# A change to a kernel

A Trainium2 kernel in Tile. Each change is traced through the code before it is run; then its result is given, and at the end why.

## The inputs

From the reference program:

~~~python
D_MODEL = 2048
BATCH = 1
SEQ = 1024
DEPTH = 1
D_MIX = D_MODEL
SB_HEADS = 8
SB_HEAD_DIM = 128
SB_WIDTH = SB_HEADS * SB_HEAD_DIM
DF_HEADS = 8
DF_QK_DIM = 64
DF_V_DIM = 2 * DF_QK_DIM
DF_WIDTH = DF_HEADS * DF_V_DIM
ROPE_DIM = DF_QK_DIM // 4
ROPE_THETA = 500000.0
PLE_DIM = 256
Q_BLOCK = 128
NORM_EPS = 1e-6
SUBLN_EPS = 1e-5
LAMBDA_STD = 0.1
IN_SIZES = (SB_WIDTH, SB_WIDTH, SB_WIDTH, SB_WIDTH,
            DF_HEADS * 2 * DF_QK_DIM, DF_HEADS * 2 * DF_QK_DIM,
            DF_WIDTH, DF_WIDTH)
IN_COLS = sum(IN_SIZES)
kernel_name = "hybrid_stickbreak_diffattn_ple"
_drawn_inputs = setup_inputs
def setup_inputs(seed: int = 0) -> dict:
    key = jax.random.key(seed)
    ks = jax.random.split(key, 16)
    f32 = jnp.float32
    nrm = lambda k, shape, scale: jax.random.normal(k, shape, f32) * scale
    return {
        "x": nrm(ks[0], (BATCH, SEQ, D_MODEL), 1.0),
        "p": nrm(ks[1], (DEPTH, BATCH, SEQ, PLE_DIM), 1.0),
        "norm_mix_g": 1.0 + nrm(ks[2], (DEPTH, D_MODEL), 0.02),
        "w_in": nrm(ks[3], (DEPTH, D_MODEL, IN_COLS), D_MODEL ** -0.5),
        "lambda_q1": nrm(ks[4], (DEPTH, DF_QK_DIM), LAMBDA_STD),
        "lambda_k1": nrm(ks[5], (DEPTH, DF_QK_DIM), LAMBDA_STD),
        "lambda_q2": nrm(ks[6], (DEPTH, DF_QK_DIM), LAMBDA_STD),
        "lambda_k2": nrm(ks[7], (DEPTH, DF_QK_DIM), LAMBDA_STD),
        "subln_g": 1.0 + nrm(ks[8], (DEPTH, DF_V_DIM), 0.02),
        "w_out": nrm(ks[9], (DEPTH, D_MIX, D_MODEL), D_MIX ** -0.5),
        "norm_ple_g": 1.0 + nrm(ks[10], (DEPTH, D_MODEL), 0.02),
        "w_ple_gate": nrm(ks[11], (DEPTH, D_MODEL, D_MODEL), D_MODEL ** -0.5),
        "w_ple_proj": nrm(ks[12], (DEPTH, PLE_DIM, D_MODEL), PLE_DIM ** -0.5),
        "norm_final_g": 1.0 + nrm(ks[13], (D_MODEL,), 0.02),
    }
def setup_inputs(seed=0):
    import zlib
    import numpy as np
    out = dict(_drawn_inputs(seed))
    spreads = {}
    factors = {'norm_mix_g': 3.93,
     'lambda_k1': 6.312,
     'lambda_q2': 6.707,
     'subln_g': 69.371,
     'norm_ple_g': 200.0,
     'norm_final_g': 21.283,
     'p': 3.172,
     'w_ple_gate': 4.517,
     'w_ple_proj': 3.175}
    for name, (base, spread) in spreads.items():
        noise = np.random.default_rng([zlib.crc32(name.encode()), seed]).standard_normal(out[name].shape)
        drawn = base * np.exp(spread * noise) if base else spread * noise
        out[name] = __import__('jax').numpy.asarray(drawn.astype(out[name].dtype))
    for name, factor in factors.items():
        out[name] = (out[name] * factor).astype(out[name].dtype)
    return out
~~~

## The kernel

This version passes the check below. Lines that stand in the diff are not repeated here, as marked.

~~~python
import math
from contextlib import ExitStack
import numpy as np
import concourse.bass as bass
import concourse.tile as tile
from concourse import mybir
from concourse import bacc as _bacc
from concourse.bass_utils import run_bass_kernel_spmd
F32 = mybir.dt.float32
F32R = mybir.dt.float32r
BF16 = mybir.dt.bfloat16
AF = mybir.ActivationFunctionType
ALU = mybir.AluOpType
AX = mybir.AxisListType
P = 128
D = 2048
S = 1024
HALF = 512
NK = D // P
H = 8
SB_SCALE = 128.0 ** -0.5
DF_SCALE = 64.0 ** -0.5
EPS = 1e-6
SUB_EPS = 1e-5
LAM0 = 0.8 - 0.6 * math.exp(0.0)
NEG = -1.0e30
def build(nc, tc, ap):
    with ExitStack() as ctx:
        _body(ctx, nc, tc, ap)
def _body(ctx, nc, tc, ap):
# ... lines 31 to 364 stand in the diff
    a["gvec"] = c(np.stack([g.reshape(NK, P).T for g in (norm_mix_g[0], norm_ple_g[0], norm_final_g)], axis=1))
    a["subg"] = c(subln_g.reshape(P, 1))
    a["lamv"] = c(np.broadcast_to(np.stack([lambda_q1[0], lambda_k1[0], lambda_q2[0], lambda_k2[0]])[None], (P, 4, 64)))
    a["ident"] = np.eye(P, dtype=np.float32)
    bf = mybir.dt.np(BF16)
    a["identb"] = np.eye(P, dtype=np.float32).astype(bf)
    i = np.arange(P)
    m = np.zeros((P, 2, P), np.float32)
    m[:, 0, :] = np.where(i[None, :] > i[:, None], 0.0, NEG)
    m[:, 1, :] = np.where(i[None, :] >= i[:, None], 0.0, NEG)
    a["masks"] = m.astype(bf)
    pos = np.arange(S - 1, -1, -1, dtype=np.float32)
    inv = (np.float32(500000.0) ** (-np.arange(0, 16, 2, dtype=np.float32) / np.float32(16))).astype(np.float32)
    ang = (pos[:, None] * inv[None, :]).astype(np.float32)
    co, si = np.cos(ang).T, np.sin(ang).T
    rope = np.zeros((2, P, S), np.float32)
    rope[0] = 1.0
    for b in (0, 64):
        rope[0, b:b + 8] = co
# ... lines 384 to 390 stand in the diff
    nc = _bacc.Bacc("TRN2", target_bir_lowering=False, num_devices=1)
    aps = {k: nc.dram_tensor(k, v.shape, mybir.dt.from_np(v.dtype), kind="ExternalInput").ap() for k, v in arrays.items()}
    aps["out"] = nc.dram_tensor("out_0_dram", (D, S), F32, kind="ExternalOutput").ap()
    with tile.TileContext(nc) as tc:
        build(nc, tc, aps)
    if not nc.is_finalized():
        nc.finalize()
    r = run_bass_kernel_spmd(nc, [arrays], core_ids=[0])
    o = np.asarray(r.results[0]["out_0_dram"]).reshape(D, S)
    return np.ascontiguousarray(o[:, ::-1].T)[None]
~~~

## The check

Each version is built for the chip and then run in the instruction-level simulator with its race detector on. The run must end, and the outputs must be finite and agree with the reference within bounds. A version can fail by a data race, a semaphore race, a deadlock, NaN or inf, wrong values, a read of memory that it has not written, or a refusal by the build. The simulator fills memory that was never written with NaN and refuses most reads of bytes that still belong to an earlier tile. Tile gives a tile its slot at its first write; tiles of one tag take their slots in the order in which the code first writes them, while other ready work may be reordered; a deadlock over slots is found when the kernel is built.

## Change 1, to the kernel above

~~~diff
--- before.py
+++ after.py
@@ -31,334 +31,406 @@
     PSUM = bass.MemoryType.PSUM
     const = ctx.enter_context(tc.tile_pool(name="const", bufs=1))
     xp = ctx.enter_context(tc.tile_pool(name="xp", bufs=1))
-    wp = ctx.enter_context(tc.tile_pool(name="wp", bufs=3))
-    ev = ctx.enter_context(tc.tile_pool(name="ev", bufs=2))
-    pp = ctx.enter_context(tc.tile_pool(name="pp", bufs=2, space=PSUM))
+    wp = ctx.enter_context(tc.tile_pool(name="wp", bufs=2))
+    ev = ctx.enter_context(tc.tile_pool(name="ev", bufs=1))
+    pp = ctx.enter_context(tc.tile_pool(name="pp", bufs=1, space=PSUM))
     dram = ctx.enter_context(tc.tile_pool(name="dram", bufs=1, space=bass.MemoryType.DRAM))
+    V, G, A, T = nc.vector, nc.gpsimd, nc.scalar, nc.tensor
     def cload(name, shape, dt=F32):
         t = const.tile(shape, dt, name=name, tag=name)
         nc.sync.dma_start(t, ap[name])
         return t
+    lastw = [None]
+    def load(dst, src):
+        if lastw[0] is None:
+            return nc.sync.dma_start(dst, src)
+        with tc.issue_after(lastw[0].ins):
+            return nc.sync.dma_start(dst, src)
+    def f32t(name, n=HALF):
+        return ev.tile([P, n], F32, name=name, tag="f32", bufs=4)
     gvec = cload("gvec", [P, 3, NK])
     subg_raw = cload("subg", [P, 1])
     ident = cload("ident", [P, P])
     identb = cload("identb", [P, P], BF16)
     masks = cload("masks", [P, 2, P], BF16)
-    onesd = const.tile([P, P], F32, name="onesd", tag="onesd")
-    nc.gpsimd.memset(onesd, 1.0 / D)
-    onesh = const.tile([P, P], F32, name="onesh", tag="onesh")
-    nc.gpsimd.memset(onesh, 1.0 / P)
+    ones = const.tile([P, P], F32, name="ones", tag="ones")
+    G.memset(ones, 1.0 / P)
     eps6 = const.tile([P, 1], F32, name="eps6", tag="eps6")
-    nc.gpsimd.memset(eps6, EPS)
+    G.memset(eps6, EPS)
     eps5 = const.tile([P, 1], F32, name="eps5", tag="eps5")
-    nc.gpsimd.memset(eps5, SUB_EPS)
+    G.memset(eps5, SUB_EPS)
     subg = const.tile([P, 1], F32, name="subg2", tag="subg2")
-    nc.vector.tensor_scalar(subg, subg_raw, 1.0 - LAM0, None, op0=ALU.mult)
-    lamv = cload("lamv", [P, 4, 64])
-    lprod = const.tile([P, 2, 64], F32, name="lprod", tag="lprod")
-    nc.vector.tensor_tensor(lprod, lamv[:, 0::2, :], lamv[:, 1::2, :], op=ALU.mult)
+    V.tensor_scalar(subg, subg_raw, 1.0 - LAM0, None, op0=ALU.mult)
+    lamv = f32t("lamv").rearrange("p (a b) -> p a b", a=8)[:, 0:4, :]
+    nc.sync.dma_start(lamv, ap["lamv"])
+    lprod = f32t("lprod").rearrange("p (a b) -> p a b", a=8)[:, 0:2, :]
+    V.tensor_tensor(lprod, lamv[:, 0::2, :], lamv[:, 1::2, :], op=ALU.mult)
     lsum = const.tile([P, 2], F32, name="lsum", tag="lsum")
-    nc.vector.reduce_sum(lsum, lprod, axis=AX.X)
-    nc.scalar.activation(lsum, lsum, AF.Exp)
+    V.reduce_sum(lsum, lprod, axis=AX.X)
+    A.activation(lsum, lsum, AF.Exp)
     lam = const.tile([P, 1], F32, name="lam", tag="lam")
-    nc.vector.tensor_tensor(lam, lsum[:, 0:1], lsum[:, 1:2], op=ALU.subtract)
-    nc.vector.tensor_scalar(lam, lam, LAM0, None, op0=ALU.add)
-    def rstd_from(ms, eps_t, eps, out, n):
-        nc.scalar.activation(out, ms, AF.Ln, bias=eps_t[:, 0:1])
-        nc.scalar.activation(out, out, AF.Exp, scale=-0.5)
-        t = ev.tile([P, n], F32, name="nt", tag="f32")
-        nc.gpsimd.tensor_tensor(t, out, out, op=ALU.mult)
-        nc.vector.scalar_tensor_tensor(t, ms, eps, t, op0=ALU.add, op1=ALU.mult)
-        nc.vector.tensor_scalar(t, t, -0.5, 1.5, op0=ALU.mult, op1=ALU.add)
-        nc.gpsimd.tensor_tensor(out, out, t, op=ALU.mult)
+    V.tensor_tensor(lam, lsum[:, 0:1], lsum[:, 1:2], op=ALU.subtract)
+    V.tensor_scalar(lam, lam, LAM0, None, op0=ALU.add)
+    def rstd_from(ms, scale, eps_t, eps, out, n):
+        A.activation(out, ms, AF.Ln, bias=eps_t[:, 0:1], scale=scale)
+        A.activation(out, out, AF.Exp, scale=-0.5)
+        t = f32t("nt", n)
+        G.tensor_tensor(t, out, out, op=ALU.mult)
+        V.scalar_tensor_tensor(t, ms, eps / scale, t, op0=ALU.add, op1=ALU.mult)
+        V.tensor_scalar(t, t, -0.5 * scale, 1.5, op0=ALU.mult, op1=ALU.add)
+        G.tensor_tensor(out, out, t, op=ALU.mult)
     class SumSq:
-        def __init__(self, n):
-            self.acc = ev.tile([P, HALF], F32, name=f"ssq{n}", tag="ssq", bufs=1)
+        def __init__(self):
+            self.acc = ev.tile([P, HALF], F32, name="ssq", tag="ssq")
             self.first = True
         def add(self, t):
             if self.first:
-                nc.scalar.activation(self.acc, t, AF.Square)
+                A.activation(self.acc, t, AF.Square)
                 self.first = False
             else:
-                s = ev.tile([P, HALF], F32, name="sq", tag="f32")
-                nc.scalar.activation(s, t, AF.Square)
-                nc.gpsimd.tensor_tensor(self.acc, self.acc, s, op=ALU.add)
+                s = f32t("sq")
+                A.activation(s, t, AF.Square)
+                G.tensor_tensor(self.acc, self.acc, s, op=ALU.add)
         def rstd(self, tag):
-            ps = pp.tile([P, HALF], F32, name="ssps", tag="t")
-            nc.tensor.matmul(ps, onesd, self.acc, start=True, stop=True)
-            out = ev.tile([P, HALF], F32, name="rstd", tag=tag, bufs=1)
-            rstd_from(ps, eps6, EPS, out, HALF)
+            ps = pp.tile([P, HALF], F32, name="ssps", tag="tp")
+            T.matmul(ps, ones, self.acc, start=True, stop=True)
+            out = f32t("rstd2") if tag is None else ev.tile([P, HALF], F32, name="rstd", tag=tag)
+            rstd_from(ps, 1.0 / NK, eps6, EPS, out, HALF)
             return out
-    def split_scaled(kt, src, gcol):
-        h = xp.tile([P, HALF], F32R, name=f"xh{kt}", tag=f"xh{kt}")
-        l = xp.tile([P, HALF], F32R, name=f"xl{kt}", tag=f"xl{kt}")
-        if gcol is None:
-            nc.scalar.copy(h, src)
-            nc.vector.tensor_tensor(l, src, h.bitcast(F32), op=ALU.subtract)
-        else:
-            nc.scalar.activation(h, src, AF.Copy, scale=gcol)
-            nc.vector.scalar_tensor_tensor(l, src, gcol, h.bitcast(F32), op0=ALU.mult, op1=ALU.subtract)
+    PROD = ((0, 0), (2, 2), (5, 5), (4, 4), (3, 3), (6, 1), (1, 6))
+    def x_forms(pool, j, raw, g1=None, g2=None):
+        f0 = raw.rearrange("p a (b n) -> p (a b) n", b=2)
+        if g1 is not None:
+            V.tensor_scalar(raw[:, 0, :], raw[:, 0, :], g1, None, op0=ALU.mult)
+            V.tensor_scalar(raw[:, 1, :], raw[:, 1, :], g2, None, op0=ALU.mult)
+        f1 = pool.tile([P, 4, 256], F32, name="f1", tag="st")
+        G.tensor_tensor(f1[:, 0, :], f0[:, 0, :], f0[:, 2, :], op=ALU.add)
+        G.tensor_tensor(f1[:, 1, :], f0[:, 0, :], f0[:, 1, :], op=ALU.subtract)
+        V.tensor_tensor(f1[:, 2, :], f1[:, 0, :], f0[:, 1, :], op=ALU.subtract)
+        V.tensor_tensor(f1[:, 3, :], f0[:, 3, :], f1[:, 2, :], op=ALU.subtract)
+        h = xp.tile([P, 7, 256], F32R, name=f"xh{j}", tag=f"xh{j}")
+        l = xp.tile([P, 7, 256], F32R, name=f"xl{j}", tag=f"xl{j}")
+        A.copy(h[:, 0:3, :], f0[:, 1:4, :])
+        V.tensor_tensor(l[:, 0:3, :], f0[:, 1:4, :], h[:, 0:3, :].bitcast(F32), op=ALU.subtract)
+        A.copy(h[:, 3:7, :], f1)
+        V.tensor_tensor(l[:, 3:7, :], f1, h[:, 3:7, :].bitcast(F32), op=ALU.subtract)
         return h, l
-    def unit(wsrc, X):
-        acc = [pp.tile([P, HALF], F32, name=f"acc{c}", tag="acc") for c in range(2)]
-        for pc in range(4):
-            raw = wp.tile([P, 2, 2, 2, P], F32, name="wraw", tag="wraw")
-            nc.sync.dma_start(raw, wsrc[pc])
-            hi = wp.tile([P, 2, 2, 2, P], F32R, name="whi", tag="whi")
-            lo = wp.tile([P, 2, 2, 2, P], F32R, name="wlo", tag="wlo")
-            nc.scalar.copy(hi, raw)
-            nc.vector.tensor_tensor(lo, raw, hi.bitcast(F32), op=ALU.subtract)
-            for k2 in range(2):
-                for kh in range(2):
-                    xh, xl = X[pc * 2 + k2 + 8 * kh]
-                    first = pc == 0 and k2 == 0 and kh == 0
-                    last = pc == 3 and k2 == 1 and kh == 1
-                    for c in range(2):
-                        nc.tensor.matmul(acc[c], hi[:, k2, kh, c, :], xh, start=first, stop=False)
-                        nc.tensor.matmul(acc[c], hi[:, k2, kh, c, :], xl, start=False, stop=False)
-                        nc.tensor.matmul(acc[c], lo[:, k2, kh, c, :], xh, start=False, stop=last)
-        return acc
+    def unit(wsrc, X, emit, filler=None, a0b=1):
+        acc = [pp.tile([P, 2, 256], F32, name=f"acc{i}", tag=f"acc{i}", bufs=a0b if i == 0 else 1) for i in range(4)]
+        for j in range(8):
+            w = wp.tile([P, 8, P], F32, name="w", tag="w", bufs=3)
+            lastw[0] = nc.sync.dma_start(w[:, 0:4, :], wsrc[j])
+            G.tensor_tensor(w[:, 4:6, :], w[:, 0, None, :].broadcast_to([P, 2, P]), w[:, 1:3, :], op=ALU.subtract)
+            G.tensor_tensor(w[:, 6, :], w[:, 1, :], w[:, 5, :], op=ALU.subtract)
+            G.tensor_tensor(w[:, 7, :], w[:, 6, :], w[:, 3, :], op=ALU.subtract)
+            wh = wp.tile([P, 7, P], F32R, name="wh", tag="wh")
+            wl = wp.tile([P, 7, P], F32R, name="wl", tag="wl")
+            A.copy(wh, w[:, 1:8, :])
+            V.tensor_tensor(wl, w[:, 1:8, :], wh.bitcast(F32), op=ALU.subtract)
+            xh, xl = X[j]
+            for n, (xi, wi) in enumerate(PROD):
+                o = acc[n // 2][:, n % 2, :]
+                st = j == 0 and n % 2 == 0
+                sp = j == 7
+                T.matmul(o, wh[:, wi, :], xh[:, xi, :], start=st, stop=False, skip_group_check=True)
+                T.matmul(o, wh[:, wi, :], xl[:, xi, :], start=False, stop=False, skip_group_check=True)
+                T.matmul(o, wl[:, wi, :], xh[:, xi, :], start=False, stop=sp, skip_group_check=True)
+            if filler is not None:
+                filler()
+        p1, p2 = acc[0][:, 0, :], acc[0][:, 1, :]
+        p6, p7 = acc[1][:, 0, :], acc[1][:, 1, :]
+        p5, p3 = acc[2][:, 0, :], acc[2][:, 1, :]
+        p4 = acc[3][:, 0, :]
+        f0 = f32t("f0")
+        f1 = f32t("f1")
+        u2 = ev.tile([P, 256], F32, name="u2", tag="u2")
+        u3 = ev.tile([P, 256], F32, name="u3", tag="u3")
+        with tc.high_priority():
+            A.copy(u2, p1)
+            V.tensor_tensor(f0[:, 256:], u2, p2, op=ALU.add)
+            V.tensor_tensor(u2, u2, p6, op=ALU.add)
+            V.tensor_tensor(u3, u2, p7, op=ALU.add)
+            V.tensor_tensor(u2, u2, p5, op=ALU.add)
+            V.tensor_tensor(f1[:, 256:], u2, p3, op=ALU.add)
+            V.tensor_tensor(f1[:, 0:256], u3, p5, op=ALU.add)
+            V.tensor_tensor(f0[:, 0:256], u3, p4, op=ALU.subtract)
+        emit(f0, f1)
     mixed_d = dram.tile([2, NK, P, HALF], F32, name="mixed_d", tag="mixed_d")
     k_d = dram.tile([2 * H, 2, P, HALF], F32R, name="k_d", tag="k_d")
     v_d = dram.tile([2 * H, 2, P, HALF], F32R, name="v_d", tag="v_d")
-    with tc.tile_pool(name="at", bufs=2) as at:
+    def attention(at, half, hd, qh, ql, K, VV, sg, steps):
+        sb = hd < H
+        nkey = HALF * len(K)
+        nb = nkey // P
+        def scores(r0, rb):
+            z = pp.tile([P, S], F32, name="z", tag="z")
+            rs = slice(rb * P, rb * P + P)
+            for ki, (kh_, kl_) in enumerate(K):
+                c0 = min(rb * P, HALF - 256) if ki == 0 else 0
+                o = z[:, ki * HALF + c0:(ki + 1) * HALF]
+                T.matmul(o, qh[r0, rs], kh_[r0, c0:], start=True, stop=False)
+                T.matmul(o, qh[r0, rs], kl_[r0, c0:], start=False, stop=False)
+                T.matmul(o, ql[r0, rs], kh_[r0, c0:], start=False, stop=(ki == 1))
+                if ki == 0:
+                    T.matmul(z[:, rs], identb, masks[:, 0 if sb else 1, :], start=False, stop=True)
+            return z
+        for pr in range(2):
+            ws = []
+            for rb in (2 * pr, 2 * pr + 1):
+                off = rb * P
+                vw = slice(off, nkey)
+                if sb:
+                    z = scores(slice(0, P), rb)
+                    pt = at.tile([P, S], F32, name="pt", tag="bt", bufs=3)
+                    bt = at.tile([P, S], F32, name="bt", tag="bt", bufs=3)
+                    st = at.tile([P, S], F32, name="st", tag="st")
+                    A.activation(pt[:, vw], z[:, vw], AF.Sigmoid, scale=-SB_SCALE)
+                    A.activation(bt[:, vw], z[:, vw], AF.Sigmoid, scale=SB_SCALE)
+                    G.tensor_scalar(st[:, off:off + 1], pt[:, off:off + 1], 0.0, 1.0, op0=ALU.mult, op1=ALU.add)
+                    V.tensor_tensor_scan(st[:, off + 1:nkey], pt[:, off:nkey - 1], pt[:, off:nkey - 1], initial=1.0, op0=ALU.mult, op1=ALU.bypass)
+                    G.tensor_tensor(bt[:, vw], st[:, vw], bt[:, vw], op=ALU.mult)
+                    ws.append(bt)
+                else:
+                    e = []
+                    r = []
+                    for c in range(2):
+                        z = scores(slice(64 * c, 64 * c + 64), rb)
+                        mx = at.tile([P, 1], F32, name="mx", tag="mx", bufs=8)
+                        V.reduce_max(mx, z[:, vw], axis=AX.X)
+                        V.tensor_scalar(mx, mx, -DF_SCALE, None, op0=ALU.mult)
+                        et = at.tile([P, S], F32, name="et", tag="bt", bufs=3)
+                        l = at.tile([P, 1], F32, name="l", tag="l", bufs=8)
+                        A.activation(et[:, vw], z[:, vw], AF.Exp, bias=mx[:, 0:1], scale=DF_SCALE, accum_out=l)
+                        V.reciprocal(l, l)
+                        e.append(et)
+                        r.append(l)
+                    V.tensor_tensor(r[1], r[1], lam, op=ALU.mult)
+                    G.tensor_scalar(e[1][:, vw], e[1][:, vw], r[1][:, 0:1], 0.0, op0=ALU.mult, op1=ALU.add)
+                    V.scalar_tensor_tensor(e[0][:, vw], e[0][:, vw], r[0][:, 0:1], e[1][:, vw], op0=ALU.mult, op1=ALU.subtract)
+                    ws.append(e[0])
+                yield
+            av = pp.tile([P, 2 * P], F32, name="av", tag="av")
+            for g0 in range(2 * pr, nb, 2):
+                tp = pp.tile([P, 2, 2, P], F32, name="tp", tag="tp")
+                wh = at.tile([P, 2, 2, P], F32R, name="awh", tag="awh", bufs=2)
+                wl = at.tile([P, 2, 2, P], F32R, name="awl", tag="awl", bufs=2)
+                for j in range(2):
+                    for b in range(2):
+                        if g0 + j < 2 * pr + b:
+                            continue
+                        T.transpose(tp[:, j, b, :], ws[b][:, (g0 + j) * P:(g0 + j + 1) * P], ident)
+                if g0 == 2 * pr:
+                    parts = [(slice(0, 1), slice(0, 1)), (slice(1, 2), slice(0, 2))]
+                    V.tensor_scalar(wh[:, 0, 1, :], tp[:, 1, 1, :], 0.0, None, op0=ALU.mult)
+                    V.tensor_scalar(wl[:, 0, 1, :], tp[:, 1, 1, :], 0.0, None, op0=ALU.mult)
+                else:
+                    parts = [(slice(0, 2), slice(0, 2))]
+                for a, b in parts:
+                    A.copy(wh[:, a, b, :], tp[:, a, b, :])
+                    V.tensor_tensor(wl[:, a, b, :], tp[:, a, b, :], wh[:, a, b, :].bitcast(F32), op=ALU.subtract)
+                for j in range(2):
+                    blk = g0 + j
+                    vh_, vl_ = VV[blk // 4]
+                    first = blk == 2 * pr
+                    last = blk == nb - 1
+                    whj = wh[:, j, :, :].rearrange("p a b -> p (a b)")
+                    wlj = wl[:, j, :, :].rearrange("p a b -> p (a b)")
+                    T.matmul(av, vh_[:, blk % 4, :], whj, start=first, stop=False)
+                    T.matmul(av, vl_[:, blk % 4, :], whj, start=False, stop=False)
+                    T.matmul(av, vh_[:, blk % 4, :], wlj, start=False, stop=last)
+                yield
+            ms_ = slice(pr * 2 * P, (pr + 1) * 2 * P)
+            if sb:
+                V.tensor_tensor(sg[:, ms_], av, sg[:, ms_], op=ALU.mult)
+            else:
+                sq = f32t("sqv", 2 * P)
+                A.activation(sq, av, AF.Square)
+                V.scalar_tensor_tensor(sg[:, ms_], av, subg[:, 0:1], sg[:, ms_], op0=ALU.mult, op1=ALU.mult)
+                msq = pp.tile([P, 2 * P], F32, name="msq", tag="tp")
+                T.matmul(msq, ones, sq, start=True, stop=True)
+                rs_ = f32t("rsub", 2 * P)
+                rstd_from(msq, 1.0, eps5, SUB_EPS, rs_, 2 * P)
+                G.tensor_tensor(sg[:, ms_], sg[:, ms_], rs_, op=ALU.mult)
+            yield
+        nc.sync.dma_start(mixed_d[half, hd], sg)
+    class Filler:
+        def __init__(self):
+            self.g = None
+            self.n = 1
+        def set(self, g, n):
+            self.flush()
+            self.g, self.n = g, n
+        def __call__(self):
+            if self.g is not None:
+                for _ in range(self.n):
+                    if next(self.g, 1):
+                        self.g = None
+                        return
+        def flush(self):
+            if self.g is not None:
+                for _ in self.g:
+                    pass
+                self.g = None
+    fill = Filler()
+    with tc.tile_pool(name="at", bufs=1) as at:
         for half in (1, 0):
             tsl = slice(half * HALF, half * HALF + HALF)
             X = []
-            ss = SumSq(half)
-            for i in range(NK):
-                kt = (i // 2) + 8 * (i % 2)
-                xt = ev.tile([P, HALF], F32, name="xt", tag="xt")
-                nc.sync.dma_start(xt, ap["xT"][kt * P:(kt + 1) * P, tsl])
-                X.append((kt, split_scaled(kt, xt, gvec[:, 0, kt:kt + 1])))
-                ss.add(xt)
-            X = dict(X)
+            ss = SumSq()
+            for j in range(8):
+                raw = at.tile([P, 2, HALF], F32, name="raw", tag="bt", bufs=3)
+                for i in range(2):
+                    kt = j + 8 * i
+                    load(raw[:, i, :], ap["xT"][kt * P:(kt + 1) * P, tsl])
+                    ss.add(raw[:, i, :])
+                X.append(x_forms(at, j, raw, gvec[:, 0, j:j + 1], gvec[:, 0, j + 8:j + 9]))
             rstd = ss.rstd("rstd")
-            cosT = at.tile([P, HALF], F32, name="cosT", tag="cosT", bufs=1)
-            sinT = at.tile([P, HALF], F32, name="sinT", tag="sinT", bufs=1)
-            nc.sync.dma_start(cosT, ap["rope"][0, :, tsl])
-            nc.sync.dma_start(sinT, ap["rope"][1, :, tsl])
+            csd = [None]
             for hd in range(2 * H):
                 sb = hd < H
                 wsrc = ap["w_in"][hd]
-                acc = unit(wsrc[0], X)
-                qk = []
-                for c, nm in ((0, "q"), (1, "k")):
-                    f = ev.tile([P, HALF], F32, name=nm + "f", tag="f32")
-                    nc.vector.tensor_tensor(f, acc[c], rstd, op=ALU.mult)
-                    if not sb:
-                        sw = ev.tile([P, HALF], F32, name="sw", tag="sw", bufs=1)
-                        nc.vector.stream_shuffle(sw, f, [i + 8 if i < 8 else i - 8 if i < 16 else i for i in range(32)])
-                        nc.gpsimd.tensor_tensor(sw, sw, sinT, op=ALU.mult)
-                        nc.gpsimd.tensor_tensor(f, f, cosT, op=ALU.mult)
-                        nc.gpsimd.tensor_tensor(f, f, sw, op=ALU.add)
-                    hi = at.tile([P, HALF], F32R, name=nm + "h", tag=nm + "h")
-                    lo = at.tile([P, HALF], F32R, name=nm + "l", tag=nm + "l")
-                    nc.scalar.copy(hi, f)
-                    nc.vector.tensor_tensor(lo, f, hi.bitcast(F32), op=ALU.subtract)
-                    qk.append((hi, lo))
-                (qh, ql), ko = qk
-                acc = unit(wsrc[1], X)
-                vf = ev.tile([P, HALF], F32, name="vf", tag="f32")
-                nc.vector.tensor_tensor(vf, acc[0], rstd, op=ALU.mult)
-                sg = at.tile([P, HALF], F32, name="sg", tag="sg")
-                gf = ev.tile([P, HALF], F32, name="gf", tag="f32")
-                nc.vector.tensor_tensor(gf, acc[1], rstd, op=ALU.mult)
-                if sb:
-                    nc.scalar.activation(sg, gf, AF.Sigmoid)
-                else:
-                    nc.scalar.activation(sg, gf, AF.Exp, scale=-1.0)
-                    nc.scalar.activation(sg, sg, AF.Ln, bias=1.0)
-                    nc.scalar.activation(sg, sg, AF.Exp, scale=-1.0)
-                nc.gpsimd.tensor_tensor(sg, sg, gf, op=ALU.mult)
-                vps = pp.tile([P, 4, P], F32, name="vps", tag="t")
-                for j in range(4):
-                    nc.tensor.transpose(vps[:, j, :], vf[:, j * P:(j + 1) * P], ident)
-                vh = at.tile([P, 4, P], F32R, name="vh", tag="vh")
-                vl = at.tile([P, 4, P], F32R, name="vl", tag="vl")
-                nc.scalar.copy(vh, vps)
-                nc.vector.tensor_tensor(vl, vps, vh.bitcast(F32), op=ALU.subtract)
+                st = {}
+                def emit_vg(f0, f1):
+                    V.tensor_tensor(f0, f0, rstd, op=ALU.mult)
+                    V.tensor_tensor(f1, f1, rstd, op=ALU.mult)
+                    sg = at.tile([P, HALF], F32, name="sg", tag="sg", bufs=2)
+                    if sb:
+                        A.activation(sg, f1, AF.Sigmoid)
+                    else:
+                        A.activation(sg, f1, AF.Exp, scale=-1.0)
+                        A.activation(sg, sg, AF.Ln, bias=1.0)
+                        A.activation(sg, sg, AF.Exp, scale=-1.0)
+                    G.tensor_tensor(sg, sg, f1, op=ALU.mult)
+                    vps = pp.tile([P, 4, P], F32, name="vps", tag="tp")
+                    for j in range(4):
+                        T.transpose(vps[:, j, :], f0[:, j * P:(j + 1) * P], ident)
+                    vh = at.tile([P, 4, P], F32R, name="vh", tag="vh", bufs=2)
+                    vl = at.tile([P, 4, P], F32R, name="vl", tag="vl", bufs=2)
+                    A.copy(vh, vps)
+                    V.tensor_tensor(vl, vps, vh.bitcast(F32), op=ALU.subtract)
+                    st["sg"], st["v"] = sg, (vh, vl)
+                def emit_qk(f0, f1):
+                    out = []
+                    if hd == H:
+                        fill.flush()
+                        csd[0] = at.tile([P, 2, HALF], F32, name="cs", tag="st")
+                        load(csd[0], ap["rope"][:, :, tsl])
+                    cs = csd[0]
+                    for f, nm in ((f0, "q"), (f1, "k")):
+                        V.tensor_tensor(f, f, rstd, op=ALU.mult)
+                        if not sb:
+                            sw = f32t("sw")
+                            V.stream_shuffle(sw, f, [i + 8 if i < 8 else i - 8 if i < 16 else i for i in range(32)])
+                            G.tensor_tensor(sw, sw, cs[:, 1, :], op=ALU.mult)
+                            G.tensor_tensor(f, f, cs[:, 0, :], op=ALU.mult)
+                            G.tensor_tensor(f, f, sw, op=ALU.add)
+                        hi = at.tile([P, HALF], F32R, name=nm + "h", tag=nm + "h")
+                        lo = at.tile([P, HALF], F32R, name=nm + "l", tag=nm + "l")
+                        A.copy(hi, f)
+                        V.tensor_tensor(lo, f, hi.bitcast(F32), op=ALU.subtract)
+                        out.append((hi, lo))
+                    st["q"], st["k"] = out
+                unit(wsrc[1], X, emit_vg, fill)
+                unit(wsrc[0], X, emit_qk, fill)
+                fill.flush()
+                (qh, ql), ko = st["q"], st["k"]
+                vh, vl = st["v"]
                 if half == 1:
-                    nc.gpsimd.dma_start(k_d[hd, 0], ko[0])
-                    nc.gpsimd.dma_start(k_d[hd, 1], ko[1])
-                    nc.gpsimd.dma_start(v_d[hd, 0], vh.rearrange("p a b -> p (a b)"))
-                    nc.gpsimd.dma_start(v_d[hd, 1], vl.rearrange("p a b -> p (a b)"))
+                    for j in range(2):
+                        G.dma_start(k_d[hd, j], ko[j])
+                        G.dma_start(v_d[hd, j], st["v"][j].rearrange("p a b -> p (a b)"))
                     K = [ko]
-                    V = [(vh, vl)]
+                    VV = [st["v"]]
                 else:
                     k2 = []
                     v2 = []
                     for j in range(2):
                         t = at.tile([P, HALF], F32R, name=f"k2{j}", tag=f"k2{j}")
-                        nc.gpsimd.dma_start(t, k_d[hd, j])
+                        G.dma_start(t, k_d[hd, j])
                         k2.append(t)
                         t = at.tile([P, 4, P], F32R, name=f"v2{j}", tag=f"v2{j}")
-                        nc.gpsimd.dma_start(t.rearrange("p a b -> p (a b)"), v_d[hd, j])
+                        G.dma_start(t.rearrange("p a b -> p (a b)"), v_d[hd, j])
                         v2.append(t)
                     K = [ko, k2]
-                    V = [(vh, vl), v2]
-                nkey = HALF * len(K)
-                mix = at.tile([P, HALF], F32, name="mix", tag="mix")
-                def scores(r0, rb):
-                    z = pp.tile([P, S], F32, name="z", tag="z")
-                    rs = slice(rb * P, rb * P + P)
-                    for ki, (kh_, kl_) in enumerate(K):
-                        c0 = min(rb * P, HALF - 256) if ki == 0 else 0
-                        o = z[:, ki * HALF + c0:(ki + 1) * HALF]
-                        nc.tensor.matmul(o, qh[r0, rs], kh_[r0, c0:], start=True, stop=False)
-                        nc.tensor.matmul(o, qh[r0, rs], kl_[r0, c0:], start=False, stop=False)
-                        nc.tensor.matmul(o, ql[r0, rs], kh_[r0, c0:], start=False, stop=(ki == 1))
-                        if ki == 0:
-                            nc.tensor.matmul(z[:, rs], identb, masks[:, 0 if sb else 1, :], start=False, stop=True)
-                    return z
-                for pr in range(2):
-                    ws = []
-                    for rb in (2 * pr, 2 * pr + 1):
-                        off = rb * P
-                        vw = slice(off, nkey)
-                        if sb:
-                            z = scores(slice(0, P), rb)
-                            pt = at.tile([P, S], F32, name="pt", tag="pt")
-                            bt = at.tile([P, S], F32, name="bt", tag="bt", bufs=3)
-                            st = at.tile([P, S], F32, name="st", tag="st", bufs=1)
-                            nc.scalar.activation(pt[:, vw], z[:, vw], AF.Sigmoid, scale=-SB_SCALE)
-                            nc.scalar.activation(bt[:, vw], z[:, vw], AF.Sigmoid, scale=SB_SCALE)
-                            nc.gpsimd.memset(st[:, off:off + 1], 1.0)
-                            nc.vector.tensor_tensor_scan(st[:, off + 1:nkey], pt[:, off:nkey - 1], pt[:, off:nkey - 1], initial=1.0, op0=ALU.mult, op1=ALU.bypass)
-                            nc.gpsimd.tensor_tensor(bt[:, vw], st[:, vw], bt[:, vw], op=ALU.mult)
-                            ws.append(bt)
-                        else:
-                            e = []
-                            r = []
-                            for c in range(2):
-                                z = scores(slice(64 * c, 64 * c + 64), rb)
-                                mx = at.tile([P, 1], F32, name="mx", tag="mx", bufs=8)
-                                nc.vector.reduce_max(mx, z[:, vw], axis=AX.X)
-                                nc.vector.tensor_scalar(mx, mx, -DF_SCALE, None, op0=ALU.mult)
-                                et = at.tile([P, S], F32, name="et", tag="pt" if c else "bt", bufs=2 if c else 3)
-                                l = at.tile([P, 1], F32, name="l", tag="l", bufs=8)
-                                nc.scalar.activation(et[:, vw], z[:, vw], AF.Exp, bias=mx[:, 0:1], scale=DF_SCALE, accum_out=l)
-                                nc.vector.reciprocal(l, l)
-                                e.append(et)
-                                r.append(l)
-                            nc.vector.tensor_tensor(r[1], r[1], lam, op=ALU.mult)
-                            nc.gpsimd.tensor_scalar(e[1][:, vw], e[1][:, vw], r[1][:, 0:1], 0.0, op0=ALU.mult, op1=ALU.add)
-                            nc.vector.scalar_tensor_tensor(e[0][:, vw], e[0][:, vw], r[0][:, 0:1], e[1][:, vw], op0=ALU.mult, op1=ALU.subtract)
-                            ws.append(e[0])
-                    av = pp.tile([P, 2 * P], F32, name="av", tag="t")
-                    nb = nkey // P
-                    for g0 in range(2 * pr, nb, 2):
-                        tp = pp.tile([P, 2, 2, P], F32, name="tp", tag="t")
-                        wh = at.tile([P, 2, 2, P], F32R, name="wh", tag="wh")
-                        wl = at.tile([P, 2, 2, P], F32R, name="wl", tag="wl")
-                        for j in range(2):
-                            for b in range(2):
-                                if g0 + j < 2 * pr + b:
-                                    continue
-                                nc.tensor.transpose(tp[:, j, b, :], ws[b][:, (g0 + j) * P:(g0 + j + 1) * P], ident)
-                        if g0 == 2 * pr:
-                            parts = [(slice(0, 1), slice(0, 1)), (slice(1, 2), slice(0, 2))]
-                            nc.vector.memset(wh[:, 0, 1, :].bitcast(F32), 0.0)
-                            nc.vector.memset(wl[:, 0, 1, :].bitcast(F32), 0.0)
-                        else:
-                            parts = [(slice(0, 2), slice(0, 2))]
-                        for a, b in parts:
-                            nc.scalar.copy(wh[:, a, b, :], tp[:, a, b, :])
-                            nc.vector.tensor_tensor(wl[:, a, b, :], tp[:, a, b, :], wh[:, a, b, :].bitcast(F32), op=ALU.subtract)
-                        for j in range(2):
-                            blk = g0 + j
-                            vh_, vl_ = V[blk // 4]
-                            first = blk == 2 * pr
-                            last = blk == nb - 1
-                            whj = wh[:, j, :, :].rearrange("p a b -> p (a b)")
-                            wlj = wl[:, j, :, :].rearrange("p a b -> p (a b)")
-                            nc.tensor.matmul(av, vh_[:, blk % 4, :], whj, start=first, stop=False)
-                            nc.tensor.matmul(av, vl_[:, blk % 4, :], whj, start=False, stop=False)
-                            nc.tensor.matmul(av, vh_[:, blk % 4, :], wlj, start=False, stop=last)
-                    ms_ = slice(pr * 2 * P, (pr + 1) * 2 * P)
-                    if sb:
-                        nc.vector.tensor_tensor(mix[:, ms_], av, sg[:, ms_], op=ALU.mult)
-                    else:
-                        sq = ev.tile([P, 2 * P], F32, name="sqv", tag="f32")
-                        nc.scalar.activation(sq, av, AF.Square)
-                        nc.vector.scalar_tensor_tensor(mix[:, ms_], av, subg[:, 0:1], sg[:, ms_], op0=ALU.mult, op1=ALU.mult)
-                        msq = pp.tile([P, 2 * P], F32, name="msq", tag="t")
-                        nc.tensor.matmul(msq, onesh, sq, start=True, stop=True)
-                        rs_ = ev.tile([P, 2 * P], F32, name="rsub", tag="rsub")
-                        rstd_from(msq, eps5, SUB_EPS, rs_, 2 * P)
-                        nc.gpsimd.tensor_tensor(mix[:, ms_], mix[:, ms_], rs_, op=ALU.mult)
-                nc.gpsimd.dma_start(mixed_d[half, hd], mix)
+                    VV = [st["v"], v2]
+                fill.set(attention(at, half, hd, qh, ql, K, VV, st["sg"], None), 1)
+        fill.flush()
     with tc.tile_pool(name="cp", bufs=1) as cp:
         for half in (1, 0):
             tsl = slice(half * HALF, half * HALF + HALF)
-            X = {}
-            for i in range(NK):
-                kt = (i // 2) + 8 * (i % 2)
-                mt = ev.tile([P, HALF], F32, name="mt", tag="xt")
-                nc.sync.dma_start(mt, mixed_d[half, kt])
-                X[kt] = split_scaled(kt, mt, None)
+            X = []
+            for j in range(8):
+                raw = cp.tile([P, 2, HALF], F32, name="rawm", tag="bt", bufs=2)
+                for i in range(2):
+                    load(raw[:, i, :], mixed_d[half, j + 8 * i])
+                X.append(x_forms(cp, j, raw))
             h = {}
-            ss = SumSq(2 + half)
+            ss = SumSq()
             pt = []
             for k in range(2):
-                praw = ev.tile([P, HALF], F32, name="praw", tag="xt")
-                nc.sync.dma_start(praw, ap["pT"][k * P:(k + 1) * P, tsl])
+                praw = f32t("praw")
+                load(praw, ap["pT"][k * P:(k + 1) * P, tsl])
                 ph = cp.tile([P, HALF], F32R, name=f"ph{k}", tag=f"ph{k}")
                 pl = cp.tile([P, HALF], F32R, name=f"pl{k}", tag=f"pl{k}")
-                nc.scalar.copy(ph, praw)
-                nc.vector.tensor_tensor(pl, praw, ph.bitcast(F32), op=ALU.subtract)
+                A.copy(ph, praw)
+                V.tensor_tensor(pl, praw, ph.bitcast(F32), op=ALU.subtract)
                 pt.append((ph, pl))
             for u in range(8):
-                acc = unit(ap["w_out"][u], X)
-                for c in range(2):
-                    ch = u + 8 * c
-                    xt = ev.tile([P, HALF], F32, name="xres", tag="xt")
-                    nc.gpsimd.dma_start(xt, ap["xT"][ch * P:(ch + 1) * P, tsl])
-                    h[ch] = cp.tile([P, HALF], F32, name=f"h{ch}", tag=f"h{ch}")
-                    nc.vector.tensor_tensor(h[ch], acc[c], xt, op=ALU.add)
-                    ss.add(h[ch])
+                def emit_h(*f):
+                    for c in range(2):
+                        ch = u + 8 * c
+                        h[ch] = cp.tile([P, HALF], F32, name=f"h{ch}", tag=f"h{ch}")
+                        load(h[ch], ap["xT"][ch * P:(ch + 1) * P, tsl])
+                        G.tensor_tensor(h[ch], h[ch], f[c], op=ALU.add)
+                        ss.add(h[ch])
+                unit(ap["w_out"][u], X, emit_h)
             rstd = ss.rstd("rstd")
-            X = {}
-            for i in range(NK):
-                kt = (i // 2) + 8 * (i % 2)
-                X[kt] = split_scaled(kt, h[kt], gvec[:, 1, kt:kt + 1])
-            ss = SumSq(4 + half)
+            X = []
+            for j in range(8):
+                raw = cp.tile([P, 2, HALF], F32, name="rawh", tag="bt", bufs=2)
+                for i in range(2):
+                    A.activation(raw[:, i, :], h[j + 8 * i], AF.Copy, scale=gvec[:, 1, j + 8 * i:j + 8 * i + 1])
+                X.append(x_forms(cp, j, raw))
+            ss = SumSq()
             for u in range(8):
-                wr = wp.tile([P, 2, 2, P], F32, name="pw", tag="wraw")
-                nc.gpsimd.dma_start(wr, ap["w_pp"][u])
-                wh = wp.tile([P, 2, 2, P], F32R, name="pwh", tag="whi")
-                wl = wp.tile([P, 2, 2, P], F32R, name="pwl", tag="wlo")
-                nc.scalar.copy(wh, wr)
-                nc.vector.tensor_tensor(wl, wr, wh.bitcast(F32), op=ALU.subtract)
+                wr = wp.tile([P, 2, 2, P], F32, name="pw", tag="w", bufs=3)
+                load(wr, ap["w_pp"][u])
+                wh = wp.tile([P, 2, 2, P], F32R, name="pwh", tag="wh")
+                wl = wp.tile([P, 2, 2, P], F32R, name="pwl", tag="wl")
+                A.copy(wh, wr)
+                V.tensor_tensor(wl, wr, wh.bitcast(F32), op=ALU.subtract)
                 ple = pp.tile([P, 2, HALF], F32, name="ple", tag="z")
                 for c in range(2):
                     for k in range(2):
-                        nc.tensor.matmul(ple[:, c, :], wh[:, k, c, :], pt[k][0], start=k == 0, stop=False)
-                        nc.tensor.matmul(ple[:, c, :], wh[:, k, c, :], pt[k][1], start=False, stop=False)
-                        nc.tensor.matmul(ple[:, c, :], wl[:, k, c, :], pt[k][0], start=False, stop=k == 1)
-                acc = unit(ap["w_gate"][u], X)
-                for c in range(2):
-                    ch = u + 8 * c
-                    gt = ev.tile([P, HALF], F32, name="gt", tag="f32")
-                    nc.vector.tensor_tensor(gt, acc[c], rstd, op=ALU.mult)
-                    nc.scalar.activation(gt, gt, AF.Sigmoid)
-                    nc.vector.tensor_tensor(gt, gt, ple[:, c, :], op=ALU.mult)
-                    nc.gpsimd.tensor_tensor(h[ch], h[ch], gt, op=ALU.add)
-                    ss.add(h[ch])
-            rstd2 = ss.rstd("rstd2")
+                        T.matmul(ple[:, c, :], wh[:, k, c, :], pt[k][0], start=k == 0, stop=False)
+                        T.matmul(ple[:, c, :], wh[:, k, c, :], pt[k][1], start=False, stop=False)
+                        T.matmul(ple[:, c, :], wl[:, k, c, :], pt[k][0], start=False, stop=k == 1)
+                def emit_g(*f):
+                    for c in range(2):
+                        ch = u + 8 * c
+                        gt = f[c]
+                        V.tensor_tensor(gt, gt, rstd, op=ALU.mult)
+                        A.activation(gt, gt, AF.Sigmoid)
+                        V.tensor_tensor(gt, gt, ple[:, c, :], op=ALU.mult)
+                        G.tensor_tensor(h[ch], h[ch], gt, op=ALU.add)
+                        ss.add(h[ch])
+                unit(ap["w_gate"][u], X, emit_g)
+            rstd2 = ss.rstd(None)
             for ch in range(NK):
-                ot = ev.tile([P, HALF], F32, name="ot", tag="xt")
-                nc.vector.scalar_tensor_tensor(ot, h[ch], gvec[:, 2, ch:ch + 1], rstd2, op0=ALU.mult, op1=ALU.mult)
-                nc.gpsimd.dma_start(ap["out"][ch * P:(ch + 1) * P, tsl], ot)
+                ot = f32t("ot")
+                V.scalar_tensor_tensor(ot, h[ch], gvec[:, 2, ch:ch + 1], rstd2, op0=ALU.mult, op1=ALU.mult)
+                nc.sync.dma_start(ap["out"][ch * P:(ch + 1) * P, tsl], ot)
 def _layout(x, p, norm_mix_g, w_in, lambda_q1, lambda_k1, lambda_q2, lambda_k2, subln_g,
             w_out, norm_ple_g, w_ple_gate, w_ple_proj, norm_final_g):
     c = np.ascontiguousarray
+    def blocks(w):
+        return c(np.stack([w[..., 0, 1, :], w[..., 0, 0, :], w[..., 1, 1, :], w[..., 1, 0, :]], axis=-2))
     def wsq(w):
-        return c(w[0].reshape(2, 4, 2, P, 2, 8, P).transpose(5, 1, 3, 2, 0, 4, 6))
+        return blocks(w[0].reshape(2, 8, P, 2, 8, P).transpose(4, 1, 2, 0, 3, 5))
     a = {}
     a["xT"] = c(x[0].T[:, ::-1])
     a["pT"] = c(p[0, 0].T[:, ::-1])
-    a["w_in"] = c(w_in[0].reshape(2, 4, 2, P, 2, 2, 2, 8, P).transpose(4, 7, 5, 1, 3, 2, 0, 6, 8).reshape(16, 2, 4, P, 2, 2, 2, P))
+    a["w_in"] = blocks(w_in[0].reshape(2, 8, P, 2, 2, 2, 8, P).transpose(3, 6, 4, 1, 2, 0, 5, 7).reshape(16, 2, 8, P, 2, 2, P))
     a["w_out"] = wsq(w_out)
     a["w_gate"] = wsq(w_ple_gate)
     a["w_pp"] = c(w_ple_proj[0].reshape(2, P, 2, 8, P).transpose(3, 1, 0, 2, 4))
@@ -384,7 +456,7 @@
         rope[0, b + 8:b + 16] = co
         rope[1, b:b + 8] = -si
         rope[1, b + 8:b + 16] = si
-    a["rope"] = rope
+    a["rope"] = c(rope.transpose(1, 0, 2))
     return a
 def kernel(**inputs):
     arrays = _layout(**{k: np.asarray(v) for k, v in inputs.items()})
~~~

### Trace

1. Hunks in order.
   - Pools: `wp` bufs 2, `ev` and `pp` bufs 1. `load` issues its DMA after the last weight DMA. `f32t` gives tag `f32` 4 slots.
   - Constants: one `ones` of 1/128; `lamv` and `lprod` live in `f32` tiles.
   - `rstd_from` takes a scale.
   - `x_forms` replaces `split_scaled`; xh/xl are [P,7,256].
   - `unit` does seven products into four PSUM tiles `acc0..3`.
   - `attention` becomes a generator driven by `Filler`; tags `bt` 3, `st` 1, q/k 1, `vh`/`vl`/`sg` 2, `awh`/`awl` 2.
   - Output phase: `bt` 2, loads into `h`, `emit_h`, `emit_g`.
   - Layouts: `blocks`, rope as (P,2,S).

2. Algebra. `blocks` stores slots 0..3 as W(kh0,c1), W(kh0,c0), W(kh1,c1), W(kh1,c0). Call them c, a, d, b. The extra slots are 4: c-a, 5: c-d, 6: a-c+d, 7: a-c+d-b. `wh` covers slots 1..7, so wi 0..6 = a, d, b, c-a, c-d, a-c+d, a-c+d-b. For X, `f0` is x, y, z, w; xi 0..6 = y, z, w, x+z, x-y, x+z-y, w-x-z+y.

3. Products by `PROD`: p1=ay, p2=bw, p6=(a-c+d)(x+z-y), p7=(c-d)(x-y), p5=(c-a)(x+z), p3=d(w-x-z+y), p4=(a-c+d-b)z. The names read from `acc` match n=0..6.
   - `f0[:,256:]` = ay+bw.
   - p1+p6+p5 = d(x+z)+(c-d)y. Adding p3 gives cy+dw; adding p7 instead gives cx+dz.
   - p1+p6+p7-p4 = ax+bz.

   All four quadrants are correct.

4. Layout. `w_in` reshape axes are kh, j, P, type, unit, c, head, col, and transpose (3,6,4,1,2,0,5,7) gives type, head, unit, j, P, kh, c, col. `wsrc[1][j]` is [P,4,P], matching `w[:, 0:4, :]`. X[j] pairs kt=j with j+8, as kh demands. `wsq` gives output chunk u+8c. Rope (P,2,S) matches `cs`.

5. PSUM flags. Does p2's lack of a start leave stale bits? At j=0, n=0 the first matmul has `start=True` and clears the whole bank; n=1 then finds clear bits and overwrites. n=1 starts only after all three n=0 matmuls, and TensorE completes matmuls in order. No later start hits that bank. n=6 opens `acc3` itself. The Trainium skill's PSUM page names this idiom for disjoint columns of one bank.

6. Banks: acc0..3 four, `z` 4096 bytes two, `tp` one, `av` one; eight in all. `a0b` stays 1. In the output phase `ple` uses `z` while the gate unit uses acc; no overlap.

7. Operands. Each V op in `unit` has at most one PSUM input (`u2`/`u3` are SBUF). GpSimd ops read `w`, `f0`, `pt`, `st`, `h`, `sg` and others: all SBUF. `T.matmul(msq, ones, sq` is fp32 on both sides. `V.tensor_scalar(wh[:, 0, 1, :], tp[:, 1, 1, :], 0.0` reads a block transposed for j=1,b=1, since 2pr+1 < 2pr+1 is false; it is written and finite. `st` column `off` becomes pt*0+1 = 1, and `pt` was written over `vw`.

8. Normalisation. `ones` gives sum/128, scale 1/16 gives sum/2048. The Newton step has (ms+16eps)·out²·(-0.5/16)+1.5, correct. For subln, scale 1.0 with 1/128 is unchanged. `ss.add(raw...)` precedes the in-place gain multiply, and Tile orders that write behind the read.

9. Filler counts. Half 1: pr0 has 2+2+1 yields, pr1 2+1+1, total 9, finishing on call 10. Half 0: 2+4+1 and 2+3+1, total 13, finishing on call 14. A head gives 16 calls before `emit_qk`. Hence single-slot `qh`, `ql`, `kh`, `kl` have no later reader in code order when rewritten. `emit_vg` comes after 8 calls, with the old head still alive: `vh`, `vl`, `sg` have two slots. `k2`/`v2` are written after `fill.flush()`.

10. Half boundary. Head 15 of half 1 is set but unstarted when half 0's `x_forms` runs. It holds q, k, v, sg only; `raw` and `f1` take free `bt` and `st` slots, `cs` having had its last read in head 15's `emit_qk`. At hd==8, `cs` takes `st` after head 7 ended. The last flush precedes the output phase.

11. Slots. sb: pt, bt, pt, bt with three `bt` slots; the first pt is dead when the fourth comes. df: e0, e1, e0', e1': live are e0, e0', e1', so three. This needs e1's slot rather than a rotation back to e0's; slots are taken from a free pool, so e1's is usable. `rstd2` in `f32` with sixteen `ot` relies on the same thing. `emit_qk` holds f0, f1 and up to two `sw`: four. Subln holds sqv, rsub, nt. `high_priority` may advance work, but first writes within a tag stay in code order, so code order remains a feasible completion. `load` waits only behind an earlier weight DMA, so no cycle.

12. SBUF bytes per partition.
    - const: 192+512+256+512+512 plus six small at 32 = 2176.
    - xp: 16×7168 = 114688.
    - wp: 12288+7168+7168 = 26624.
    - ev: 8192+2048+2048+1024+1024 = 14336.
    - at: bt 12288, st 4096, q/k 8192, mx and l 512, awh/awl 8192, sg 4096, vh/vl 8192, k2/v2 8192 = 53760.

    Sum 211584. The limit 224 KiB less 16 KiB is 212992, leaving 1408 bytes. cp is 8192+4096+8192+32768 = 53248, smaller. It fits, narrowly.

13. Collisions. On `av`, ScalarE Square and the VectorE multiply read one bank with no data link; they are accesses to one tile, and Tile serialises same-bank pairs of two engines within a tensor. `tp` with V and A readers is the same case. DRAM tiles `k_d`, `v_d`, `mixed_d` are tracked pool tiles, so the move of the `mixed_d` store to the sync queue keeps its dependency.

14. Accuracy. The seven-product scheme adds cancellation of a few units of fp32 rounding; the hi/lo split still drops only lo·lo. Gate pre-activations are large because `norm_ple_g` is scaled by 200, but relative error near 1e-6 leaves them stable under the sigmoid.

15. Weighing. No fault was followed to a failure. The riskiest new access is the single-slot rewrite of `qh`/`kh` beside the interleaved attention, closed by 14 steps against 16 calls and by Tile's release tracking. What remains is the space margin of about 1,200 bytes and the dependence of `bt` and `f32` on free-pool slots. The forecast is a pass.

Verdict before the run: it passes the check (chance of passing: 80 in 100).

### Result

The version passed the check.

## Why change 1 passed

A near version deadlocked:

~~~text
DeadlockException: Deadlock detected!
Tile v20_12860 (needed by I-12861, InstDMACopy from kernel.py::349) is waiting for a slot of tag 'v20' (without tag= or offset=, a tile's tag is its name) of pool 'at' (bufs=1); all of that tag's slots are held by v20_12136.
Tile v21_12864 (needed by I-12865, InstDMACopy from kernel.py::349) is waiting for a slot of tag 'v21' (without tag= or offset=, a tile's tag is its name) of pool 'at' (bufs=1); all of that tag's slots are held by v21_12140.
[cut]
~~~

From that version to this one:

~~~diff
--- before.py
+++ after.py
@@ -286,11 +286,9 @@
                 X.append(x_forms(at, j, raw, gvec[:, 0, j:j + 1], gvec[:, 0, j + 8:j + 9]))
             rstd = ss.rstd("rstd")
+            csd = [None]
             for hd in range(2 * H):
                 sb = hd < H
                 wsrc = ap["w_in"][hd]
                 st = {}
-                if hd == H:
-                    cs = at.tile([P, 2, HALF], F32, name="cs", tag="st")
-                    load(cs, ap["rope"][:, :, tsl])
                 def emit_vg(f0, f1):
                     V.tensor_tensor(f0, f0, rstd, op=ALU.mult)
@@ -314,4 +312,9 @@
                 def emit_qk(f0, f1):
                     out = []
+                    if hd == H:
+                        fill.flush()
+                        csd[0] = at.tile([P, 2, HALF], F32, name="cs", tag="st")
+                        load(csd[0], ap["rope"][:, :, tsl])
+                    cs = csd[0]
                     for f, nm in ((f0, "q"), (f1, "k")):
                         V.tensor_tensor(f, f, rstd, op=ALU.mult)
~~~

The easiest place to break is tag `st`, which has one slot. The rope tile takes it at hd==8 and keeps it until head 15's `emit_qk` has read `cs`. Head 7's attention is deferred: `fill.set(...)` only stores the generator, and its four `st` tiles are traced later, inside head 8's units.

In the passing version `csd[0] = at.tile(... tag="st")` stands in `emit_qk`, after 16 filler calls. Head 7 needs 10 calls in half 1 and 14 in half 0, so all its `st` tiles come first. The `fill.flush()` beside it finds nothing left and only makes the order explicit.

The near version created and loaded `cs` before both units. Head 7's `st` tiles then stood behind a tile whose last readers are eight differential heads on. Those heads need the single q/k slots that head 7's attention still holds, which closes the cycle.

The printed message names only `v20` and `v21`, not `st`. Likely these are victims: half 0's first reloads can run early once `k_d` and `v_d` are written, one set holds the slot, and the next waits on attention that never runs. The cut part is not printed. The rule comes from the stated build behaviour (slot at first write, code order within a tag) and from the code.

The trace in hindsight. Step 10 decided it, resting on the counts of step 9: "At hd==8, `cs` takes `st` after head 7 ended". Recounted, half 1 gives 5+4 = 9 yields and half 0 gives 7+6 = 13, against 16 calls. Step 10 did not spell out the cycle that an earlier `cs` would close.

Step 12 recounts to 211584 of about 212,800 bytes, about 1,200 spare.

Step 11's reuse of e1's slot and step 14's error estimate rested partly on assumption. The pass settles the build's slot doubts and the values for the check's inputs. Step 13's bank serialisation on the chip is not run.

To carry over. When work is deferred into a generator, list by tag the tiles it will write later. A long-lived tile placed in a one-slot tag must be first written after the last of them, or the slot wait can become a cycle.
